# A change to a kernel

A Trainium2 kernel in raw Bass. Each change is traced through the code before it is run; then its result is given, and at the end why.

## The inputs

From the reference program:

~~~python
D_MODEL = 1024
BATCH = 1
SEQ = 512
DEPTH = 1
GRID_W = 64
CTX_LEN = 256
MIX_WIDTH = D_MODEL
POOL_WIDTH = MIX_WIDTH // 2
N_POOL_GROUPS = 4
POOL_GROUP_DIM = POOL_WIDTH // N_POOL_GROUPS
POOL_WINDOWS = (2, 4, 8, 16)
ATTN_WIDTH = MIX_WIDTH - POOL_WIDTH
N_HEADS = 8
HEAD_DIM = ATTN_WIDTH // N_HEADS
NA_KH = 8
NA_KW = 16
NA_QB = 16
NA_KB = 32
NA_NCB = GRID_W // NA_QB
D_FF = 4 * D_MODEL
N_MOD = 6
EPS = 1e-6
N_MEM = 256
MLA_HEADS = 4
QK_NOPE = 128
QK_ROPE = 64
QK_HEAD = QK_NOPE + QK_ROPE
V_HEAD = 128
Q_LORA = 384
KV_LORA = 256
ROPE_THETA = 10000.0
Q_BLOCK = 128
HG_HEADS = 4
HG_DK = 128
HG_DV = 128
HG_CHUNK = 64
MEM_HEADS = 4
MEM_HEAD_DIM = 128
MLA_WIDTH = MLA_HEADS * V_HEAD
HG_KWIDTH = HG_HEADS * HG_DK
HG_WIDTH = HG_HEADS * HG_DV
MEM_WIDTH = MEM_HEADS * MEM_HEAD_DIM
MIX_WIDTH_2 = MLA_WIDTH + HG_WIDTH + MEM_WIDTH
D_FF_2 = -(-8 * D_MODEL // (3 * 256)) * 256
IN_WIDTH = Q_LORA + KV_LORA + QK_ROPE + 2 * HG_KWIDTH + 2 * HG_WIDTH + MEM_WIDTH
def setup_inputs(seed=0):
    out = dict(first_inputs(seed))
    for name, value in second_inputs(seed + 1).items():
        if name != "x":
            out[name + "_2"] = value
    return out
def setup_inputs(seed=0):
    import zlib
    import numpy as np
    out = dict(_drawn_inputs(seed))
    spreads = {}
    factors = {'rpb': 8.0,
     'q_a_norm_2': 3.98,
     'mla_q_norm_2': 4.108,
     'mla_k_norm_2': 4.073,
     'hg_lb_logits_2': 8.0,
     'hg_out_norm_2': 4.307,
     'mem_q_norm_2': 3.57,
     'mla_out_norm_2': 3.622,
     'mem_out_norm_2': 3.83,
     'norm_ffn_2': 2.766}
    for name, (base, spread) in spreads.items():
        noise = np.random.default_rng([zlib.crc32(name.encode()), seed]).standard_normal(out[name].shape)
        drawn = base * np.exp(spread * noise) if base else spread * noise
        out[name] = __import__('jax').numpy.asarray(drawn.astype(out[name].dtype))
    for name, factor in factors.items():
        out[name] = (out[name] * factor).astype(out[name].dtype)
    return out
~~~

## The kernel

This version passes the check below. Parts that the changes do not touch are left out, as marked.

~~~python
from contextlib import ExitStack
import numpy as np
import concourse.bass as bass
from concourse import mybir
F32 = mybir.dt.float32
F32R = mybir.dt.float32r
U8 = mybir.dt.uint8
I32 = mybir.dt.int32
ALU = mybir.AluOpType
ACT = mybir.ActivationFunctionType
AX = mybir.AxisListType.X
EPS = 1e-6
NEG = -1e30
NRAW = 4
NHL = 3
AHEAD = 2
CB = 8
VEC = {}
def _vec_layout():
    at = 0
    for name, n in (("b_mod", 48), ("g_pre_mix", 8), ("g_post_mix", 8), ("g_pre_mlp", 8), ("g_post_mlp", 8),
                    ("pool_scale", 4), ("norm_mix_2", 8), ("norm_mem_2", 8), ("q_a_norm_2", 3),
                    ("kv_a_norm_2", 2), ("mla_q_n", 1), ("mla_q_r", 1), ("mla_k_n", 1), ("mla_k_r", 1),
                    ("lb0", 4), ("lb1", 4), ("hg_out_norm_2", 4), ("mem_q", 1), ("mem_k", 1),
                    ("mla_out_norm_2", 4), ("mem_out_norm_2", 4), ("norm_ffn_2", 8), ("cc", 16)):
        VEC[name] = (at, n)
        at += n
    return at
NVEC = _vec_layout()
O_ID, O_PERM, O_NA, O_CAUSAL, O_INVF, NCST = 0, 128, 256, 1024, 1152, 1153
def plan_weights():
    plan = []
    def tile(name, m, ks, raw=False):
        plan.extend((name, k, m, raw) for k in ks)
    def wide(name, m0, ks):
        plan.extend((name, k, m0 + j, False) for k in ks for j in range(4))
    for m in range(16):
        tile("w_mod", m, range(8), True)
    nxt = 16
    for m in range(12):
        tile("w_in", m, range(8))
        for _ in range(3 if m < 8 else 2):
            tile("w_mod", nxt, range(8), True)
            nxt += 1
    assert nxt == 48
    wide("w_in", 12, range(8))
    for m in range(8):
        tile("w_out", m, range(8))
    for half in range(2):
        for m in range(16):
            tile("w_mlp_in", 16 * half + m, range(8))
        for m in range(8):
            tile("w_mlp_out", m, range(16 * half, 16 * half + 16))
    for m in range(4):
        tile("w_mem_kv_2", m, range(8))
    wide("w_mem_kv_2", 4, range(8))
    for m in (22, 23, 24, 25):
        tile("w_in_2", m, range(8))
    for m in range(3):
        tile("w_in_2", m, range(8))
    for m in (4, 5, 0, 1, 2, 3):
        tile("w_uq_2", m, range(3))
    plan.extend([None] * 6)
    for m in range(3, 6):
        tile("w_in_2", m, range(8))
    for m in range(4):
        tile("w_ukv_2", m, range(2))
    wide("w_ukv_2", 4, range(2))
    for m in (6, 7, 8, 9, 10, 11, 12, 13, 18, 19, 20, 21):
        tile("w_in_2", m, range(8))
    wide("w_in_2", 14, range(8))
    for m in range(8):
        tile("w_out_2", m, range(12))
    for half in range(2):
        for m in range(11):
            tile("w_gate_2", 11 * half + m, range(8))
            tile("w_up_2", 11 * half + m, range(8))
        for m in range(8):
            tile("w_down_2", m, range(11 * half, 11 * half + 11))
    assert len(plan) % CB == 0
    for c in range(0, len(plan), CB):
        assert len({b[3] for b in plan[c:c + CB] if b}) == 1
    return plan
PLAN = plan_weights()
NCHUNK = len(PLAN) // CB
class Eng:
    def __init__(self, e, sem):
        self.e, self.sem, self.n, self.seen = e, sem, 0, {}
    def wait(self, *toks):
        for t in toks:
            if t is None:
                continue
            if isinstance(t, list):
                self.wait(*t)
                continue
            sem, val = t
            if self.seen.get(sem.name, 0) < val:
                self.e.wait_ge(sem, val)
                self.seen[sem.name] = val
    def sig(self, ins):
        self.n += 1
        ins.then_inc(self.sem, 1)
        return (self.sem, self.n)
class Slot:
    def __init__(self, ap):
        self.ap, self.free, self.held = ap, [], False
    def take(self):
        assert not self.held
        self.held = True
        return self.free
    def give(self, *toks):
        assert self.held
        self.held = False
        self.free = list(toks)
class Ring:
    def __init__(self, slots):
        self.slots, self.i = slots, 0
    def next(self):
        s = self.slots[self.i % len(self.slots)]
        self.i += 1
        return s
def build(nc, xt, xn, ctxt, memt, pos, wall, vec, cst, invc, hmask, rpbg, poolw, out, dbg=None):
    ctx = ExitStack()
    with ctx:
        uid = [0]
        def sb(stack, name, shape, dt=F32):
            uid[0] += 1
            return stack.enter_context(nc.sbuf_tensor(f"{name}_{uid[0]}", shape, dt))
        def sem(name):
            return ctx.enter_context(nc.semaphore(name))
        T = Eng(nc.tensor, sem("s_pe"))
        V = Eng(nc.vector, sem("s_dve"))
        A = Eng(nc.scalar, sem("s_act"))
        G = Eng(nc.gpsimd, sem("s_pool"))
        S = Eng(nc.sync, sem("s_sp"))
        def op(E, waits, ins):
            E.wait(*waits)
            return E.sig(ins(E.e))
        dsem = [0]
        def dma(E, waits, pairs):
            E.wait(*waits)
            dsem[0] += 1
            s = sem(f"s_dma{dsem[0]}")
            for dst, src in pairs:
                E.e.dma_start(dst, src).then_inc(s, 16)
            return (s, 16 * len(pairs))
        def view(ap, off, dims):
            return bass.AP(ap.tensor, ap.offset + off, [list(ap.ap[0])] + dims)
# ... lines 149 to 152 left out
        hH = sb(ctx, "hH", [128, 8, 512], F32R)
        hL = sb(ctx, "hL", [128, 8, 512], F32R)
        vecs = sb(ctx, "vecs", [128, NVEC])
        cs = sb(ctx, "cst", [128, NCST])
        ones = sb(ctx, "ones", [128, 128])
        eps = sb(ctx, "eps", [128, 1])
        mod = sb(ctx, "mod", [128, 48, 2])
        coef = sb(ctx, "coef", [128, 5, 8])
# ... lines 161 to 164 left out
        banks = [Slot(ctx.enter_context(nc.psum_tensor(f"bank{i}", [128, 512], F32))[:, :]) for i in range(8)]
        LIN = Ring(banks[0:4])
        SC = Ring(banks[4:7])
        PT = Ring(banks[2:4])
        OUTB = Ring(banks[0:2])
        STAT = banks[7]
        def vc(name, j=0):
            at = VEC[name][0] + j
            return vecs[:, at:at + 1]
        def vcs(name):
            at, n = VEC[name]
            return vecs[:, at:at + n]
        ident = cs[:, O_ID:O_ID + 128]
        perm = cs[:, O_PERM:O_PERM + 128]
        class Stream:
            def __init__(self):
                self.sems = [sem(f"s_raw{i}") for i in range(NRAW)]
                self.raw_free = [[] for _ in range(NRAW)]
                self.hl_free = [[] for _ in range(NHL)]
                self.loaded, self.ready, self.slot = {}, {}, {}
                self.issued = self.prepared = self.nsplit = self.at = 0
                self.last = [[] for _ in range(NCHUNK)]
            def is_raw(self, c):
                return PLAN[c * CB][3]
            def load(self, c):
                assert c == self.issued
                s = c % NRAW
                S.wait(*self.raw_free[s])
                nc.sync.dma_start(raw[s][:, :], wall[c]).then_inc(self.sems[s], 16)
                self.loaded[c] = (self.sems[s], 16 * (c // NRAW + 1))
                self.issued += 1
            def freed(self, c, toks):
                self.raw_free[c % NRAW] = toks
                self.freed_set.add(c)
                while self.issued < NCHUNK and (self.issued - NRAW) in self.freed_set:
                    self.load(self.issued)
            def begin(self):
                self.freed_set = set()
                for c in range(NRAW):
                    self.load(c)
            def prepare(self, c):
# ... lines 206 to 221 left out
                self.freed(c, [rounded, rest])
            def block(self, name, k, m, width=1):
                while PLAN[self.at] is None:
                    self.at += 1
                assert PLAN[self.at][:3] == (name, k, m), (PLAN[self.at], name, k, m)
                c, p = divmod(self.at, CB)
                self.at += width
                while self.prepared <= min(c + AHEAD, NCHUNK - 1) and self.can_prepare(c):
                    self.prepare(self.prepared)
                ends = self.at % CB == 0 or PLAN[self.at] is None
                lo, hi = p * 128, (p + width) * 128
                if self.is_raw(c):
                    return raw[c % NRAW][:, lo:hi], None, self.ready[c], c if ends else None
                h = self.slot[c]
                return wH[h][:, lo:hi], wL[h][:, lo:hi], self.ready[c], c if ends else None
            def can_prepare(self, c):
                p = self.prepared
                if p not in self.loaded:
                    assert p > c
                    return False
                if self.is_raw(p) or p == c:
                    return True
                return sum(not self.is_raw(x) for x in range(c, p + 1)) <= NHL
            def used(self, c, tok):
                if self.is_raw(c):
                    self.freed(c, [tok])
                else:
                    self.hl_free[self.slot[c]] = [tok]
        W = Stream()
        def products(o, w_h, w_l, x_h, x_l, first, last):
            nc.tensor.matmul(o, w_h, x_h, start=first, stop=False)
            nc.tensor.matmul(o, w_h, x_l, start=False, stop=False)
            return nc.tensor.matmul(o, w_l, x_h, start=False, stop=last)
        def linear(name, m, ks, xs, outs):
            tok = None
            for n, k in enumerate(ks):
                w_h, w_l, ready, ends = W.block(name, k, m)
                T.wait(ready)
                for x, o in zip(xs, outs):
                    x_h, x_l, xt_ = x(k)
                    T.wait(xt_)
                    mm = products(o, w_h, w_l, x_h, x_l, n == 0, n == len(ks) - 1)
                if ends is not None or n == len(ks) - 1:
                    tok = T.sig(mm)
                if ends is not None:
                    W.used(ends, tok)
            return tok
        def linear_rows(name, m0, ks, tiles, outs):
            for n, k in enumerate(ks):
                w_h, w_l, ready, ends = W.block(name, k, m0, 4)
                T.wait(ready)
                for x, o in zip(tiles, outs):
                    x_h, x_l, xt_ = x(k)
                    T.wait(xt_)
                    nc.tensor.matmul(o, x_h, w_h, start=n == 0, stop=False)
                    nc.tensor.matmul(o, x_h, w_l, start=False, stop=False)
                    mm = nc.tensor.matmul(o, x_l, w_h, start=False, stop=n == len(ks) - 1)
                if ends is not None or n == len(ks) - 1:
                    tok = T.sig(mm)
                if ends is not None:
                    W.used(ends, tok)
            return tok
        def rest_of(E, src, high, low, toks):
            return op(E, toks, lambda e: e.tensor_tensor(low, src, high.bitcast(F32), ALU.subtract))
        def split(src, high, low, toks, war=(), E1=None, E2=None):
            a = op(E1 or A, [*toks, *war],
                   lambda e: e.activation(high, src, ACT.Copy) if (E1 or A) is A else e.tensor_copy(high, src))
            b = rest_of(E2 or G, src, high, low, [*toks, a, *war])
            return [a, b]
        class Squares:
            def __init__(self, n, E=None):
                self.slot = acc.next()
                self.war = self.slot.take()
                self.n, self.tok, self.E = n, None, E or G
                self.ap = self.slot.ap[:, 0:n]
            def add(self, src, toks):
                if self.tok is None:
                    self.tok = op(A, [*toks, *self.war], lambda e: e.activation(self.ap, src, ACT.Square))
                    return self.tok
                t = tmp.next()
                war = t.take()
                q = t.ap[:, 0:self.n]
                a = op(A, [*toks, *war], lambda e: e.activation(q, src, ACT.Square))
                self.tok = op(self.E, [a, self.tok],
                              lambda e: e.tensor_tensor(self.ap, self.ap, q, ALU.add))
                t.give(self.tok)
                return a
        def inv_rms(parts, n, features):
            war = STAT.take()
            T.wait(*war)
            for i, (sq, rows, toks) in enumerate(parts):
                T.wait(*toks)
                mm = nc.tensor.matmul(STAT.ap[:, 0:n], ones[rows[0]:rows[1], :], sq,
                                      start=i == 0, stop=i == len(parts) - 1)
            summed = T.sig(mm)
            r = rsr.next()
            war = r.take()
            rs = r.ap[:, 0:n]
            ln = op(A, [summed, *war], lambda e: e.activation(rs, STAT.ap[:, 0:n], ACT.Ln,
                                                              bias=eps[:, 0:1], scale=1.0 / features))
            STAT.give(ln)
            ex = op(A, [ln], lambda e: e.activation(rs, rs, ACT.Exp, scale=-0.5))
            return r, rs, ex, summed
        def norm_tiles(srcs, rs, rs_tok, gain, dst, toks, war=(), shift=None):
            done = []
            for j, src in enumerate(srcs):
                t = tmp.next()
                tw = t.take()
                n = src.shape[-1]
                f = t.ap[:, 0:n]
                if shift is None:
                    a = op(V, [rs_tok, *toks[j], *tw], lambda e: e.scalar_tensor_tensor(
                        out=f, in0=src, scalar=gain(j), in1=rs, op0=ALU.mult, op1=ALU.mult))
                else:
                    a = op(V, [rs_tok, *toks[j], *tw], lambda e: e.tensor_tensor(f, src, rs, ALU.mult))
                    a = op(A, [a], lambda e: e.activation(f, f, ACT.Identity, bias=shift(j), scale=gain(j)))
                high, low = dst(j)
                if j % 2:
                    d = split(f, high, low, [a], war, V, G)
                else:
                    d = split(f, high, low, [a], war, A, V)
                t.give(*d)
                done.append(d)
            return done
        def attention(items, scale):
            P = Ring([Slot(sb(ast, "P", [128, 512])[:, :]) for _ in range(3)])
            PTs = Ring([Slot(sb(ast, "PTs", [128, 512])[:, :]) for _ in range(2)])
            st = [dict() for _ in items]
            def scores(i):
                it, b = items[i], SC.next()
                st[i]["bank"] = b
                T.wait(*b.take(), *it["toks"])
                for lhsT, rhs, c0, c1, first, last in it["s"]:
                    mm = nc.tensor.matmul(b.ap[:, c0:c1], lhsT, rhs, start=first, stop=last)
                st[i]["s"] = T.sig(mm)
            def softmax(i):
                it, b = items[i], st[i]["bank"]
                w = it["w"]
                ready = [st[i]["s"]]
                for c0, c1, term, tt in it["add"]:
                    o = b.ap[:, c0:c1]
                    if len(term.shape) == 3:
                        o = o.rearrange("p (a b) -> p a b", b=term.shape[-1])
                    ready = [op(V, [*ready, *tt], lambda e: e.tensor_tensor(o, o, term, ALU.add))]
                sm = small.next()
                war = sm.take()
                mx = op(V, [*ready, *war], lambda e: e.tensor_reduce(sm.ap[:, 0:1], b.ap[:, 0:w], AX, ALU.max,
                                                                     negate=True))
                if scale != 1.0:
                    mx = op(V, [mx], lambda e: e.tensor_scalar(sm.ap[:, 0:1], sm.ap[:, 0:1], scale, None,
                                                               ALU.mult))
                p = P.next()
                pw = p.take()
                ex = op(A, [mx, *pw], lambda e: e.activation(p.ap[:, 0:w], b.ap[:, 0:w], ACT.Exp,
                                                             bias=sm.ap[:, 0:1], scale=scale,
                                                             accum_out=sm.ap[:, 1:2]))
                b.give(ex, mx)
                rc = op(V, [ex], lambda e: e.reciprocal(sm.ap[:, 2:3], sm.ap[:, 1:2]))
                nm = op(G, [ex, rc], lambda e: e.tensor_scalar(p.ap[:, 0:w], p.ap[:, 0:w], sm.ap[:, 2:3],
                                                               None, ALU.mult))
                sm.give(nm, rc)
                st[i]["p"], st[i]["nm"] = p, nm
            def turn(i):
                it, p = items[i], st[i]["p"]
                w = it["w"]
                b = PT.next()
                T.wait(*b.take(), st[i]["nm"])
                for c in range(0, w, 128):
                    mm = nc.tensor.transpose(b.ap[:, c:c + 128], p.ap[:, c:c + 128], ident)
                tr = T.sig(mm)
                p.give(tr)
                q = PTs.next()
                qw = q.take()
                E = A if i % 2 else V
                cp = op(E, [tr, *qw], lambda e: e.activation(q.ap[:, 0:w], b.ap[:, 0:w], ACT.Copy)
                        if E is A else e.tensor_copy(q.ap[:, 0:w], b.ap[:, 0:w]))
                b.give(cp)
                st[i]["q"], st[i]["cp"] = q, cp
            def values(i):
                it, q = items[i], st[i]["q"]
                o, war = it["out"]()
                T.wait(st[i]["cp"], *war, *it["vtoks"])
                for n, v in enumerate(it["v"]):
                    mm = nc.tensor.matmul(o, v, q.ap[:, 128 * n:128 * n + 128], start=n == 0,
                                          stop=n == len(it["v"]) - 1)
                pv = T.sig(mm)
                q.give(pv)
                if it["after"]:
                    it["after"](pv)
            n = len(items)
            for i in range(n + 3):
                if i < n:
                    scores(i)
                    softmax(i)
                if 0 <= i - 2 < n:
                    turn(i - 2)
                if 0 <= i - 3 < n:
                    values(i - 3)
        t_vec = dma(S, [], [(vecs[:, :], vec)])
        st1 = ExitStack()
        hcH = sb(st1, "hcH", [128, 8, 256], F32R)
        hcL = sb(st1, "hcL", [128, 8, 256], F32R)
        xin = ExitStack()
        xq = sb(xin, "xq", [128, 8, 512])
        t_x = [dma(S, [], [(xq[:, 4 * i:4 * i + 4, :], xt[:, 4 * i:4 * i + 4, :])]) for i in range(2)]
        W.begin()
        t_cst = dma(A, [], [(cs[:, :], cst)])
        xc = sb(xin, "xc", [128, 8, 256])
        t_c = dma(A, [], [(xc[:, :, :], ctxt)])
        t_xn = dma(A, [], [(xT[:, :, :], xn)])
        t_one = op(V, [], lambda e: e.memset(ones[:, :], 1.0))
        t_eps = op(V, [], lambda e: e.memset(eps[:, :], EPS))
        T.wait(t_one)
        A.wait(t_eps)
        t_cc = op(A, [t_vec], lambda e: e.activation(vcs("cc"), vcs("cc"), ACT.Silu))
        nc.scalar.preload_act_table_set("natural_log_exp_and_others")
        V.wait(t_vec)
        G.wait(t_vec)
        cc = vcs("cc")
        def mod_tile(m, o):
            for k in range(8):
                w, _, ready, ends = W.block("w_mod", k, m)
                T.wait(ready, t_cc)
                mm = nc.tensor.matmul(o, w, cc[:, 2 * k:2 * k + 2], start=k == 0, stop=k == 7)
            tok = T.sig(mm)
            W.used(ends, tok)
            return tok
        def mod_out(m0, m1, b, tok):
            bm = vcs("b_mod")[:, m0:m1]
            return op(V, [tok], lambda e: e.tensor_tensor(
                mod[:, m0:m1, :], b.ap[:, 0:2 * (m1 - m0)].rearrange("p (m a) -> p m a", a=2),
                view(bm, 0, [[1, m1 - m0], [0, 2]]), ALU.add))
        sq = Squares(512, V)
        for j in range(8):
            sq.add(xq[:, j, :], [t_x[j // 4]])
        sqc = Squares(256, V)
        for j in range(8):
            sqc.add(xc[:, j, :], [t_c])
        r1, rs1, t_rs1, u1 = inv_rms([(sq.ap, (0, 128), [sq.tok])], 512, 1024)
        sq.slot.give(u1)
        r2, rs2, t_rs2, u2 = inv_rms([(sqc.ap, (0, 128), [sqc.tok])], 256, 1024)
        sqc.slot.give(u2)
        b = LIN.next()
        T.wait(*b.take())
        for m in range(16):
            tok = mod_tile(m, b.ap[:, 2 * m:2 * m + 2])
        t_mod = mod_out(0, 16, b, tok)
        b.give(t_mod)
        gp = vcs("g_pre_mix")
        t_co = op(V, [t_mod], lambda e: e.scalar_tensor_tensor(
            out=coef[:, 0, :], in0=mod[:, 8:16, 0], scalar=1.0, in1=gp, op0=ALU.add, op1=ALU.mult))
        t_co = op(V, [t_mod], lambda e: e.scalar_tensor_tensor(
            out=coef[:, 1, :], in0=mod[:, 8:16, 1], scalar=1.0, in1=gp, op0=ALU.add, op1=ALU.mult))
        A.wait(t_co)
        t_h = norm_tiles([xq[:, j, :] for j in range(8)], rs1, t_rs1, lambda j: coef[:, 0, j:j + 1],
                         lambda j: (hH[:, j, :], hL[:, j, :]), [[t_x[j // 4]] for j in range(8)],
                         shift=lambda j: mod[:, j, 0:1])
        r1.give(*t_h[-1], *t_h[-2])
        t_hc = norm_tiles([xc[:, j, :] for j in range(8)], rs2, t_rs2, lambda j: coef[:, 1, j:j + 1],
                          lambda j: (hcH[:, j, :], hcL[:, j, :]), [[t_c]] * 8,
                          shift=lambda j: mod[:, j, 1:2])
        r2.give(*t_hc[-1], *t_hc[-2])
        X = lambda k: (hH[:, k, :], hL[:, k, :], t_h[k])
        XC = lambda k: (hcH[:, k, :], hcL[:, k, :], t_hc[k])
        xin.close()
        stage = [(E.sem, E.n) for E in (V, A, G)]
        for E in (V, A, G):
# ... lines 489 to 494 left out
        vC = sb(st1, "vC", [128, 2, 512])
        pst = ExitStack()
        up = sb(pst, "up", [128, 4, 528])
        pa = Ring([Slot(sb(pst, "pa", [128, 528])[:, :]) for _ in range(2)])
        icn = sb(pst, "icn", [128, 4, 512])
        pw = sb(pst, "pw", [128, 4, 128])
        t_pw = dma(A, [], [(pw[:, :, :], poolw), (icn[:, :, :], invc.partition_broadcast(128))])
        t_pad = [op(G, [], lambda e: e.memset(up[:, :, 0:8], 0.0)),
                 op(G, [], lambda e: e.memset(up[:, :, 520:528], 0.0))]
        mb = banks[7]
        mb_m0 = 16
        nxt = 16
        t_mods = []
        T.wait(*mb.take())
        t_u, t_q, t_k = [], [], []
        for m in range(12):
            b = LIN.next()
            T.wait(*b.take())
            if m < 8:
                tok = linear("w_in", m, range(8), [X], [b.ap])
            else:
                b2 = LIN.next()
                T.wait(*b2.take())
                tok = linear("w_in", m, range(8), [X, XC], [b.ap, b2.ap[:, 0:256]])
# ... lines 519 to 523 left out
            elif m < 8:
                e_ = op(A, [tok], lambda e: e.activation(qT[:, m - 4, :], b.ap, ACT.Copy, scale=0.125))
                t_q.append(e_)
            else:
                e_ = op(A, [tok], lambda e: e.activation(kT[:, m - 8, :], b.ap, ACT.Copy))
                e2 = op(A, [tok], lambda e: e.activation(kcT[:, m - 8, :], b2.ap[:, 0:256], ACT.Copy))
                b2.give(e2)
                t_k.append([e_, e2])
            b.give(e_)
            for _ in range(3 if m < 8 else 2):
                tok = mod_tile(nxt, mb.ap[:, 2 * (nxt - mb_m0):2 * (nxt - mb_m0) + 2])
                nxt += 1
        t_mod2 = mod_out(16, 48, mb, tok)
        mb.give(t_mod2)
        vb = [banks[i] for i in (0, 1, 2, 3, 4, 5)]
        for b in vb:
            T.wait(*b.take())
        tl = [lambda k, i=i: (hH[:, k, 128 * i:128 * i + 128], hL[:, k, 128 * i:128 * i + 128], t_h[k])
              for i in range(4)]
        tl += [lambda k, i=i: (hcH[:, k, 128 * i:128 * i + 128], hcL[:, k, 128 * i:128 * i + 128], t_hc[k])
               for i in range(2)]
        t_proj = linear_rows("w_in", 12, range(8), tl, [b.ap for b in vb])
        t_v = []
        for i, b in enumerate(vb):
            dst = vE[:, i, :] if i < 4 else vC[:, i - 4, :]
            E = A if i % 2 else V
            e_ = op(E, [t_proj], lambda e: e.activation(dst, b.ap, ACT.Copy) if E is A
                    else e.tensor_copy(dst, b.ap))
            b.give(e_)
            t_v.append(e_)
        t_vo = dma(G, t_v[0:4], [(vO[64 * h:64 * h + 64, i, :], vE[64 - 64 * h:128 - 64 * h, i + h, :])
                                 for i in range(3) for h in range(2)])
        t_mix = [None] * 8
        for g, w in enumerate((2, 4, 8, 16)):
            cur, cw, L, step = up[:, g, :], [t_u[g], *t_pad], 528, 1
# ... lines 559 to 575 left out
            t2 = op(G, [t1], lambda e: e.tensor_tensor(t.ap, t.ap, up[:, g, 8:520], ALU.subtract))
            b = LIN.next()
            T.wait(*b.take(), t2, t_pw)
            tok = T.sig(nc.tensor.matmul(b.ap, pw[:, g, :], t.ap, start=True, stop=True))
            t.give(tok)
            t = tmp.next()
            e_ = op(A, [tok, *t.take()], lambda e: e.activation(t.ap, b.ap, ACT.Copy, scale=vc("pool_scale", g)))
            b.give(e_)
            d = split(t.ap, hH[:, g, :], hL[:, g, :], [e_], [t_proj])
            t.give(*d)
            t_mix[g] = d
        pst.close()
        stage = [(E.sem, E.n) for E in (T, V, A, G)]
        for E in (V, A, G):
            E.wait(*stage)
        ast = ExitStack()
        bra = Ring([Slot(sb(ast, "bra", [128, 720])) for _ in range(2)])
        bms = Ring([Slot(sb(ast, "bms", [128, 3, 256])) for _ in range(2)])
        bsem = sem("s_bias")
        bias_n = [0]
        BM = {}
        def bias(h):
            s = bra.next()
            G.wait(*s.take())
            for i in range(16):
                nc.gpsimd.dma_start(s.ap[8 * i:8 * i + 8, 0:713],
                                    bass.AP(rpbg.tensor, rpbg.offset + 945 * h + 15 * i, [[1, 8], [1, 713]])
                                    ).then_inc(bsem, 16)
            bias_n[0] += 256
            t_ld = (bsem, bias_n[0])
            m = bms.next()
            war = m.take()
            toks = []
            for n, j0 in enumerate((16, 8, 0)):
                src = s.ap[:, :].rearrange("p (j f) -> p j f", f=15)[:, 16 - j0:48 - j0, 0:8][:, ::-1, ::-1]
                toks.append(op(V, [t_ld, t_cst, *war], lambda e: e.tensor_tensor(
                    m.ap[:, n, :].rearrange("p (j f) -> p j f", f=8), src,
                    cs[:, O_NA + 256 * n:O_NA + 256 * n + 256].rearrange("p (j f) -> p j f", f=8), ALU.add)))
            s.give(*toks)
            BM[h] = (m, toks)
        items = []
        KS = (0, 64, 192, 256)
        state = {}
        for h in range(8):
            r0 = 64 * (h % 2)
            for nb in range(4):
                ks = KS[nb]
                s_ = [(qT[r0:r0 + 64, h // 2, 128 * nb:128 * nb + 128], kT[r0:r0 + 64, h // 2, ks:ks + 256],
                       0, 256, True, True),
                      (qT[r0:r0 + 64, h // 2, 128 * nb:128 * nb + 128], kcT[r0:r0 + 64, h // 2, :],
                       256, 512, True, True)]
                src = [(vE, ks // 128 + i) if ks % 128 == 0 else (vO, (ks - 64) // 128 + i) for i in range(2)]
                v_ = [a[:, i, 64 * h:64 * h + 64] for a, i in src]
                v_ += [vC[:, i, 64 * h:64 * h + 64] for i in range(2)]
                def out_(h=h, nb=nb, r0=r0):
                    war = []
                    if h % 2 == 0 and nb == 0:
                        state["o"] = OUTB.next()
                        war = state["o"].take()
                    return state["o"].ap[r0:r0 + 64, 128 * nb:128 * nb + 128], war
                def after_(pv, h=h, nb=nb):
                    if h % 2 == 0 or nb < 3:
                        return
                    b = state["o"]
                    t = tmp.next()
                    e_ = op(A, [pv, *t.take()], lambda e: e.activation(
                        t.ap.rearrange("p (r c) -> p c r", c=64), b.ap.rearrange("p (c r) -> p c r", r=8),
                        ACT.Copy))
                    b.give(e_)
                    d = split(t.ap, hH[:, 4 + h // 2, :], hL[:, 4 + h // 2, :], [e_], [t_proj])
                    t.give(*d)
                    t_mix[4 + h // 2] = d
                items.append(dict(s=s_, toks=[t_q[h // 2], *t_k[h // 2], t_cst], w=512, v=v_,
                                  vtoks=[*t_v, t_vo], out=out_, after=after_,
                                  add=None, h=h, n=(0, 1, 1, 2)[nb]))
        class Adds:
            def __init__(self, it, last):
                self.it, self.last = it, last
            def __iter__(self):
                h, n = self.it["h"], self.it["n"]
                if h not in BM:
                    bias(h)
                m, toks = BM[h]
                yield 0, 256, m.ap[:, n, :], toks
                if self.last:
                    m.give((V.sem, V.n))
        for i, it in enumerate(items):
            it["add"] = Adds(it, i % 4 == 3)
        attention(items, 1.0)
        ast.close()
        st1.close()
        def linear_out(name, ks, xs, dst, war):
            sq = Squares(512)
            toks = []
            for m in range(8):
                b = LIN.next()
                T.wait(*b.take())
                tok = linear(name, m, ks, [xs], [b.ap])
                e_ = op(A, [tok, *war], lambda e: e.activation(dst[:, m, :], b.ap, ACT.Copy))
                e2 = sq.add(b.ap, [tok])
                b.give(e_, e2)
                toks.append([e_])
            return toks, sq
        def add_norm(y, toks, sq, c, t_res):
            r, rs, t_rs, u = inv_rms([(sq.ap, (0, 128), [sq.tok])], 512, 1024)
            sq.slot.give(u)
            done = []
            for j in range(8):
                a = op(V, [t_rs, *toks[j]], lambda e: e.scalar_tensor_tensor(
                    out=y[:, j, :], in0=y[:, j, :], scalar=coef[:, c, j:j + 1], in1=rs, op0=ALU.mult,
                    op1=ALU.mult))
                done.append([op(V if j % 2 else G, [a, *t_res[j]],
                                lambda e: e.tensor_tensor(xT[:, j, :], xT[:, j, :], y[:, j, :], ALU.add))])
            r.give(a)
            return done
        st2 = ExitStack()
        y = sb(st2, "y", [128, 8, 512])
        stage = [(E.sem, E.n) for E in (T, V, A, G)] + [t_vo]
        for E in (T, V, A, G):
            E.wait(*stage)
        t_cg = op(V, [t_mod2], lambda e: e.tensor_tensor(coef[:, 2, :], mod[:, 16:24, 0], vcs("g_post_mix"), ALU.mult))
        t_cg = op(V, [t_mod2], lambda e: e.scalar_tensor_tensor(
            out=coef[:, 3, :], in0=mod[:, 32:40, 0], scalar=1.0, in1=vcs("g_pre_mlp"), op0=ALU.add, op1=ALU.mult))
        t_cg = op(V, [t_mod2], lambda e: e.tensor_tensor(coef[:, 4, :], mod[:, 40:48, 0], vcs("g_post_mlp"), ALU.mult))
        V.wait(t_cg)
        A.wait(t_cg)
        MX = lambda k: (hH[:, k, :], hL[:, k, :], t_mix[k])
        t_y, sq = linear_out("w_out", range(8), MX, y, [])
        t_wo = (T.sem, T.n)
        t_r = add_norm(y, t_y, sq, 2, [[t_xn]] * 8)
        def residual_norm(t_r, gain, shift, war, n=512):
            sq = Squares(512, V)
            for j in range(8):
                sq.add(xT[:, j, :], t_r[j])
            r, rs, t_rs, u = inv_rms([(sq.ap, (0, 128), [sq.tok])], 512, 1024)
            sq.slot.give(u)
            t = norm_tiles([xT[:, j, :] for j in range(8)], rs, t_rs, gain,
                           lambda j: (hH[:, j, :], hL[:, j, :]), t_r, war, shift)
            r.give(*t[-1], *t[-2])
            return t
        t_h = residual_norm(t_r, lambda j: coef[:, 3, j:j + 1], lambda j: mod[:, 24 + j, 0:1], [t_wo])
        bH = sb(st2, "bH", [128, 16, 512], F32R)
        bL = sb(st2, "bL", [128, 16, 512], F32R)
        t_b = [[] for _ in range(16)]
        t_free = []
        X = lambda k: (hH[:, k, :], hL[:, k, :], t_h[k])
        for half in range(2):
            for m in range(16):
                b = LIN.next()
                T.wait(*b.take())
                tok = linear("w_mlp_in", 16 * half + m, range(8), [X], [b.ap])
# ... lines 727 to 733 left out
            XB = lambda k: (bH[:, k - 16 * half, :], bL[:, k - 16 * half, :], t_b[k - 16 * half])
# ... lines 735 to 762 left out
        for E in (T, V, A, G, S):
# ... lines 764 to 769 left out
        X = lambda k: (hH[:, k, :], hL[:, k, :], t_h[k])
        XT = [lambda k, i=i: (hH[:, k, 128 * i:128 * i + 128], hL[:, k, 128 * i:128 * i + 128], t_h[k])
              for i in range(4)]
        def project(name, m, ks, xs, n=512):
            b = LIN.next()
            T.wait(*b.take())
            return b, linear(name, m, ks, [xs], [b.ap[:, 0:n]])
        def head_norm(dst, b, tok, gain, n, war=()):
            e_ = op(A, [tok, *war], lambda e: e.activation(dst, b.ap[:, 0:n], ACT.Copy))
            t = tmp.next()
            s_ = op(A, [tok, *t.take()], lambda e: e.activation(t.ap[:, 0:n], b.ap[:, 0:n], ACT.Square))
            b.give(e_, s_)
            r, rs, t_rs, u = inv_rms([(t.ap[:, 0:n], (0, 128), [s_])], n, 128)
            t.give(u)
            d = op(V, [t_rs, e_], lambda e: e.scalar_tensor_tensor(out=dst, in0=dst, scalar=gain, in1=rs,
                                                                   op0=ALU.mult, op1=ALU.mult))
            r.give(d)
            return d
        def group_out(o4, toks, gain, m0):
            sq = Squares(512, V)
            for j in range(4):
                sq.add(o4[:, j, :], toks[j])
            r, rs, t_rs, u = inv_rms([(sq.ap, (0, 128), [sq.tok])], 512, 512)
            sq.slot.give(u)
            t = norm_tiles([o4[:, j, :] for j in range(4)], rs, t_rs, lambda j: vc(gain, j),
                           lambda j: (mix[m0][0][:, j, :], mix[m0][1][:, j, :]), toks)
            r.give(*t[-1], *t[-2])
            t_m[m0:m0 + 4] = t
# ... lines 798 to 800 left out
        ast = sm_
# ... lines 802 to 806 left out
        sq = Squares(256, V)
# ... lines 808 to 814 left out
        XM = lambda k: (hmH[:, k, :], hmL[:, k, :], t_hm[k])
        XMT = [lambda k, i=i: (hmH[:, k, 128 * i:128 * i + 128], hmL[:, k, 128 * i:128 * i + 128], t_hm[k])
# ... lines 817 to 824 left out
        tok = linear_rows("w_mem_kv_2", 4, range(8), XMT, [b.ap for b in vb])
# ... lines 826 to 832 left out
        for E in (V, A, G):
# ... lines 834 to 842 left out
            def out_(m=m):
                def f(nb):
                    war = []
                    if nb == 0:
                        st["o"] = OUTB.next()
                        war = st["o"].take()
                    return st["o"].ap[:, 128 * nb:128 * nb + 128], war
                return f
            def after_(nb):
                def f(pv):
                    if nb < 3:
                        return
                    b = st["o"]
                    e_ = op(A, [pv], lambda e: e.activation(o4[:, m, :], b.ap, ACT.Copy))
                    b.give(e_)
                    tl[m] = [e_]
                return f
            return out_(), after_
        t_oM = [None] * 4
        items = []
# ... lines 863 to 874 left out
        for E in (T, V, A, G, S):
# ... lines 876 to 879 left out
        ast = sl
# ... lines 881 to 885 left out
        war = [tp[0].take(), tp[1].take()]
# ... lines 887 to 889 left out
        TWO_PI = 6.283185307179586
# ... lines 891 to 893 left out
        MAGIC = 12582912.0
        LIM = 3.1415925
# ... lines 896 to 910 left out
        nc.scalar.preload_act_table_set("natural_log_exp_and_others")
        def rope(dst, tok):
            b = LIN.next()
            T.wait(*b.take(), tok, t_cst)
            sw = T.sig(nc.tensor.matmul(b.ap, perm, dst, start=True, stop=True))
            t = tmp.next()
            x1 = op(V, [sw, t_sin, *t.take()], lambda e: e.tensor_tensor(t.ap, b.ap, sinT[:, :], ALU.mult))
            b.give(x1)
            x2 = op(V, [sw, t_cos], lambda e: e.tensor_tensor(dst, dst, cosT[:, :], ALU.mult))
            x3 = op(V, [x1, x2], lambda e: e.tensor_tensor(dst, dst, t.ap, ALU.add))
            t.give(x3)
            return x3
# ... lines 923 to 942 left out
        CQ = lambda k: (cH[:, k, :], cL[:, k, :], t_c[k])
# ... lines 944 to 970 left out
        for E in (V, A, G):
# ... lines 972 to 979 left out
        CK = lambda k: (cH[:, k, :], cL[:, k, :], t_c[k])
        b, tok = project("w_in_2", 5, range(8), X)
# ... lines 982 to 1003 left out
        tok = linear_rows("w_ukv_2", 4, range(2),
                          [lambda k, i=i: (cH[:, k, 128 * i:128 * i + 128], cL[:, k, 128 * i:128 * i + 128], t_c[k])
                           for i in range(4)], [b.ap for b in vb])
# ... lines 1007 to 1013 left out
        for E in (V, A, G):
# ... lines 1015 to 1017 left out
        items = []
# ... lines 1019 to 1034 left out
        for E in (T, V, A, G, S):
# ... lines 1036 to 1087 left out
        tok = t_proj = linear_rows("w_in_2", 14, range(8), XT, [b.ap for b in vb])
# ... lines 1089 to 1094 left out
        PX = Ring([Slot(sb(sg, "PX", [128, 2, 512])) for _ in range(1)])
        AA = Ring([Slot(sb(sg, "AA", [128, 512])) for _ in range(2)])
        EE = Ring([Slot(sb(sg, "EE", [128, 512])) for _ in range(3)])
        KX = Ring([Slot(sb(sg, "KX", [128, 512])) for _ in range(1)])
        SS = Ring([Slot(sb(sg, "SS", [128, 3, 128])) for _ in range(1)])
# ... lines 1100 to 1108 left out
            def level(l, lhs, rhs, toks):
                b = LIN.next()
                T.wait(*b.take(), *toks)
                for c in range(4):
                    mm = nc.tensor.matmul(b.ap[:, 128 * c:128 * c + 128], lhs[:, 128 * c:128 * c + 128],
                                          rhs[:, 128 * c:128 * c + 128], start=True, stop=True)
                tok = T.sig(mm)
                t = op(V, [tok, t_a, t_hm8], lambda e: e.copy_predicated(four(aa.ap[:, :]), msk(l), four(b.ap)))
                b.give(t)
                return tok, t
# ... lines 1119 to 1193 left out
        for E in (T, V, A, G, S):
# ... lines 1195 to 1197 left out
        MM = lambda k: (mix[k // 4 * 4][0][:, k % 4, :], mix[k // 4 * 4][1][:, k % 4, :], t_m[k])
# ... lines 1199 to 1206 left out
        for E in (V, A, G):
# ... lines 1208 to 1211 left out
        X = lambda k: (hH[:, k, :], hL[:, k, :], t_h[k])
# ... lines 1213 to 1215 left out
        for half in range(2):
# ... lines 1217 to 1227 left out
            XB = lambda k: (bH[:, k - 11 * half, :], bL[:, k - 11 * half, :], t_b[k - 11 * half])
# ... lines 1229 to 1267 left out
def _feature_major(a):
    return np.ascontiguousarray(a.T.reshape(-1, 128, a.shape[0]).transpose(1, 0, 2))
def _columns(v):
    return np.ascontiguousarray(v).reshape(-1, 128).T
# ... lines 1272 to 1283 left out
    mats.update(w_in_2=w2, w_uq_2=uq, w_ukv_2=ukv)
# ... lines 1285 to 1303 left out
    rpbg = np.ascontiguousarray(rp[:, ::-1, ::-1]).reshape(8, 945)
# ... lines 1305 to 1311 left out
def kernel(**inputs):
    import concourse.bacc as bacc
    from concourse.bass_utils import run_bass_kernel_spmd as run
    nc = bacc.Bacc("TRN2", target_bir_lowering=False, num_devices=1)
    arrays = _arrays({k: np.asarray(v) for k, v in inputs.items()})
    aps = {k: nc.dram_tensor(f"in_{k}", a.shape, mybir.dt.from_np(a.dtype), kind="ExternalInput").ap()
           for k, a in arrays.items()}
    out = nc.dram_tensor("out_x", (128, 8, 512), F32, kind="ExternalOutput").ap()
    build(nc, *aps.values(), out)
    r = run(nc, [{f"in_{k}": a for k, a in arrays.items()}], core_ids=[0])
    y = r.results[0]["out_x"]
    return np.ascontiguousarray(y.transpose(1, 0, 2).reshape(1024, 512).T)[None]
~~~

## The check

Each version is built for the chip and then run in the instruction-level simulator with its race detector on. The run must end, and the outputs must be finite and agree with the reference within bounds. A version can fail by a data race, a semaphore race, a deadlock, NaN or inf, wrong values, a read of memory that it has not written, or a refusal by the build. The simulator fills memory that was never written with NaN and refuses most reads of bytes that still belong to an earlier tile. The race detector takes semaphore waits and drains, with what follows from them, as order. Queue order serves between TensorE's matmuls and transposes, except in the row-tile case below; on another engine it does not order a compute instruction's write after an earlier compute instruction's read, whatever the distance. It also counts as data races, when nothing orders them, two engines on one PSUM bank and 32-partition quadrant, reads included; two matmuls from different row tiles of one tiling mode into one bank and quadrant; and two Pool instructions in which different Q7 cores both read or both write the same 16 partitions, the cores being counted from each operand's start partition. A wait on an engine's compute instruction covers its earlier compute instructions. Most reads of SBUF or PSUM bytes last written under another tensor's name are refused, padding included.

## Change 1, to the kernel above

~~~diff
--- before.py
+++ after.py
@@ -36,16 +36,20 @@
         plan.extend((name, k, m0 + j, False) for k in ks for j in range(4))
     for m in range(16):
         tile("w_mod", m, range(8), True)
-    nxt = 16
+    late = iter([(sec, k) for sec in range(2, 6) for k in range(8)])
+    def mod_rows():
+        sec, k = next(late)
+        plan.extend(("w_mod", k, 8 * sec + j, True) for j in range(8))
     for m in range(12):
         tile("w_in", m, range(8))
-        for _ in range(3 if m < 8 else 2):
-            tile("w_mod", nxt, range(8), True)
-            nxt += 1
-    assert nxt == 48
+        mod_rows()
     wide("w_in", 12, range(8))
+    for _ in range(16):
+        mod_rows()
     for m in range(8):
         tile("w_out", m, range(8))
+        if m < 4:
+            mod_rows()
     for half in range(2):
         for m in range(16):
             tile("w_mlp_in", 16 * half + m, range(8))
@@ -248,6 +252,31 @@
                 else:
                     self.hl_free[self.slot[c]] = [tok]
         W = Stream()
+        macc = sb(ctx, "macc", [128, 1024])
+        late = dict(n=0, tok=None, war=None, out=[None] * 6)
+        cc = vcs("cc")
+        def mod_rows():
+            sec, k = 2 + late["n"] // 8, late["n"] % 8
+            late["n"] += 1
+            w, _, ready, ends = W.block("w_mod", k, 8 * sec, 8)
+            ck = cc[:, 2 * k:2 * k + 1]
+            if k == 0:
+                t = op(V, [ready, t_cc, late["war"]], lambda e: e.tensor_scalar(macc[:, :], w, ck, None, ALU.mult))
+            else:
+                t = op(V, [ready, late["tok"]], lambda e: e.scalar_tensor_tensor(
+                    out=macc[:, :], in0=w, scalar=ck, in1=macc[:, :], op0=ALU.mult, op1=ALU.add))
+            late["tok"] = t
+            W.used(ends, t)
+            if k == 7:
+                T.wait(*STAT.take(), t)
+                for j in range(8):
+                    mm = nc.tensor.matmul(STAT.ap[:, j:j + 1], macc[:, 128 * j:128 * j + 128], ones[:, 0:1],
+                                          start=True, stop=True)
+                late["war"] = T.sig(mm)
+                d = op(V, [late["war"]], lambda e: e.tensor_tensor(
+                    mod[:, 8 * sec:8 * sec + 8, 0], STAT.ap[:, 0:8], vcs("b_mod")[:, 8 * sec:8 * sec + 8], ALU.add))
+                STAT.give(d)
+                late["out"][sec] = d
         def products(o, w_h, w_l, x_h, x_l, first, last):
             nc.tensor.matmul(o, w_h, x_h, start=first, stop=False)
             nc.tensor.matmul(o, w_h, x_l, start=False, stop=False)
@@ -343,7 +372,7 @@
                 t.give(*d)
                 done.append(d)
             return done
-        def attention(items, scale):
+        def attention(items, scale, tick=None):
             P = Ring([Slot(sb(ast, "P", [128, 512])[:, :]) for _ in range(3)])
             PTs = Ring([Slot(sb(ast, "PTs", [128, 512])[:, :]) for _ in range(2)])
             st = [dict() for _ in items]
@@ -377,7 +406,7 @@
                                                              accum_out=sm.ap[:, 1:2]))
                 b.give(ex, mx)
                 rc = op(V, [ex], lambda e: e.reciprocal(sm.ap[:, 2:3], sm.ap[:, 1:2]))
-                nm = op(G, [ex, rc], lambda e: e.tensor_scalar(p.ap[:, 0:w], p.ap[:, 0:w], sm.ap[:, 2:3],
+                nm = op(V, [ex, rc], lambda e: e.tensor_scalar(p.ap[:, 0:w], p.ap[:, 0:w], sm.ap[:, 2:3],
                                                                None, ALU.mult))
                 sm.give(nm, rc)
                 st[i]["p"], st[i]["nm"] = p, nm
@@ -392,7 +421,7 @@
                 p.give(tr)
                 q = PTs.next()
                 qw = q.take()
-                E = A if i % 2 else V
+                E = A if i % 4 else V
                 cp = op(E, [tr, *qw], lambda e: e.activation(q.ap[:, 0:w], b.ap[:, 0:w], ACT.Copy)
                         if E is A else e.tensor_copy(q.ap[:, 0:w], b.ap[:, 0:w]))
                 b.give(cp)
@@ -417,6 +446,8 @@
                     turn(i - 2)
                 if 0 <= i - 3 < n:
                     values(i - 3)
+                if tick:
+                    tick(i)
         t_vec = dma(S, [], [(vecs[:, :], vec)])
         st1 = ExitStack()
         hcH = sb(st1, "hcH", [128, 8, 256], F32R)
@@ -437,7 +468,6 @@
         nc.scalar.preload_act_table_set("natural_log_exp_and_others")
         V.wait(t_vec)
         G.wait(t_vec)
-        cc = vcs("cc")
         def mod_tile(m, o):
             for k in range(8):
                 w, _, ready, ends = W.block("w_mod", k, m)
@@ -457,14 +487,14 @@
         sqc = Squares(256, V)
         for j in range(8):
             sqc.add(xc[:, j, :], [t_c])
+        b = LIN.next()
+        T.wait(*b.take())
+        for m in range(16):
+            tok = mod_tile(m, b.ap[:, 2 * m:2 * m + 2])
         r1, rs1, t_rs1, u1 = inv_rms([(sq.ap, (0, 128), [sq.tok])], 512, 1024)
         sq.slot.give(u1)
         r2, rs2, t_rs2, u2 = inv_rms([(sqc.ap, (0, 128), [sqc.tok])], 256, 1024)
         sqc.slot.give(u2)
-        b = LIN.next()
-        T.wait(*b.take())
-        for m in range(16):
-            tok = mod_tile(m, b.ap[:, 2 * m:2 * m + 2])
         t_mod = mod_out(0, 16, b, tok)
         b.give(t_mod)
         gp = vcs("g_pre_mix")
@@ -501,11 +531,6 @@
         t_pw = dma(A, [], [(pw[:, :, :], poolw), (icn[:, :, :], invc.partition_broadcast(128))])
         t_pad = [op(G, [], lambda e: e.memset(up[:, :, 0:8], 0.0)),
                  op(G, [], lambda e: e.memset(up[:, :, 520:528], 0.0))]
-        mb = banks[7]
-        mb_m0 = 16
-        nxt = 16
-        t_mods = []
-        T.wait(*mb.take())
         t_u, t_q, t_k = [], [], []
         for m in range(12):
             b = LIN.next()
@@ -530,11 +555,7 @@
                 b2.give(e2)
                 t_k.append([e_, e2])
             b.give(e_)
-            for _ in range(3 if m < 8 else 2):
-                tok = mod_tile(nxt, mb.ap[:, 2 * (nxt - mb_m0):2 * (nxt - mb_m0) + 2])
-                nxt += 1
-        t_mod2 = mod_out(16, 48, mb, tok)
-        mb.give(t_mod2)
+            mod_rows()
         vb = [banks[i] for i in (0, 1, 2, 3, 4, 5)]
         for b in vb:
             T.wait(*b.take())
@@ -589,29 +610,36 @@
         for E in (V, A, G):
             E.wait(*stage)
         ast = ExitStack()
-        bra = Ring([Slot(sb(ast, "bra", [128, 720])) for _ in range(2)])
+        bra = Ring([Slot(sb(ast, "bra", [128, 2, 720])) for _ in range(2)])
         bms = Ring([Slot(sb(ast, "bms", [128, 3, 256])) for _ in range(2)])
-        bsem = sem("s_bias")
+        bsem = [sem("s_bias0"), sem("s_bias1")]
         bias_n = [0]
         BM = {}
+        loaded = {}
+        def bias_load(g):
+            r = bra.next()
+            S.wait(*r.take())
+            for i in range(16):
+                nc.sync.dma_start(r.ap[8 * i:8 * i + 8, :, 0:713],
+                                  bass.AP(rpbg.tensor, rpbg.offset + 1890 * g + 15 * i, [[1, 8], [945, 2], [1, 713]])
+                                  ).then_inc(bsem[g % 2], 16)
+            loaded[g] = (r, (bsem[g % 2], 256 * (g // 2 + 1)))
         def bias(h):
-            s = bra.next()
-            G.wait(*s.take())
-            for i in range(16):
-                nc.gpsimd.dma_start(s.ap[8 * i:8 * i + 8, 0:713],
-                                    bass.AP(rpbg.tensor, rpbg.offset + 945 * h + 15 * i, [[1, 8], [1, 713]])
-                                    ).then_inc(bsem, 16)
-            bias_n[0] += 256
-            t_ld = (bsem, bias_n[0])
+            if h == 0:
+                bias_load(0)
+            s, t_ld = loaded[h // 2]
+            if h % 2 == 0 and h < 6:
+                bias_load(h // 2 + 1)
             m = bms.next()
             war = m.take()
             toks = []
             for n, j0 in enumerate((16, 8, 0)):
-                src = s.ap[:, :].rearrange("p (j f) -> p j f", f=15)[:, 16 - j0:48 - j0, 0:8][:, ::-1, ::-1]
+                src = s.ap[:, h % 2, :].rearrange("p (j f) -> p j f", f=15)[:, 16 - j0:48 - j0, 0:8][:, ::-1, ::-1]
                 toks.append(op(V, [t_ld, t_cst, *war], lambda e: e.tensor_tensor(
                     m.ap[:, n, :].rearrange("p (j f) -> p j f", f=8), src,
                     cs[:, O_NA + 256 * n:O_NA + 256 * n + 256].rearrange("p (j f) -> p j f", f=8), ALU.add)))
-            s.give(*toks)
+            if h % 2:
+                s.give(*toks)
             BM[h] = (m, toks)
         items = []
         KS = (0, 64, 192, 256)
@@ -661,10 +689,10 @@
                     m.give((V.sem, V.n))
         for i, it in enumerate(items):
             it["add"] = Adds(it, i % 4 == 3)
-        attention(items, 1.0)
+        attention(items, 1.0, lambda i: mod_rows() if i % 2 == 0 and i < 32 else None)
         ast.close()
         st1.close()
-        def linear_out(name, ks, xs, dst, war):
+        def linear_out(name, ks, xs, dst, war, tick=None):
             sq = Squares(512)
             toks = []
             for m in range(8):
@@ -675,6 +703,8 @@
                 e2 = sq.add(b.ap, [tok])
                 b.give(e_, e2)
                 toks.append([e_])
+                if tick:
+                    tick(m)
             return toks, sq
         def add_norm(y, toks, sq, c, t_res):
             r, rs, t_rs, u = inv_rms([(sq.ap, (0, 128), [sq.tok])], 512, 1024)
@@ -693,15 +723,16 @@
         stage = [(E.sem, E.n) for E in (T, V, A, G)] + [t_vo]
         for E in (T, V, A, G):
             E.wait(*stage)
-        t_cg = op(V, [t_mod2], lambda e: e.tensor_tensor(coef[:, 2, :], mod[:, 16:24, 0], vcs("g_post_mix"), ALU.mult))
-        t_cg = op(V, [t_mod2], lambda e: e.scalar_tensor_tensor(
+        MX = lambda k: (hH[:, k, :], hL[:, k, :], t_mix[k])
+        t_y, sq = linear_out("w_out", range(8), MX, y, [], lambda m: mod_rows() if m < 4 else None)
+        t_wo = (T.sem, T.n)
+        t_cg = op(V, late["out"][2:], lambda e: e.tensor_tensor(coef[:, 2, :], mod[:, 16:24, 0], vcs("g_post_mix"),
+                                                               ALU.mult))
+        t_cg = op(V, [], lambda e: e.scalar_tensor_tensor(
             out=coef[:, 3, :], in0=mod[:, 32:40, 0], scalar=1.0, in1=vcs("g_pre_mlp"), op0=ALU.add, op1=ALU.mult))
-        t_cg = op(V, [t_mod2], lambda e: e.tensor_tensor(coef[:, 4, :], mod[:, 40:48, 0], vcs("g_post_mlp"), ALU.mult))
+        t_cg = op(V, [], lambda e: e.tensor_tensor(coef[:, 4, :], mod[:, 40:48, 0], vcs("g_post_mlp"), ALU.mult))
         V.wait(t_cg)
         A.wait(t_cg)
-        MX = lambda k: (hH[:, k, :], hL[:, k, :], t_mix[k])
-        t_y, sq = linear_out("w_out", range(8), MX, y, [])
-        t_wo = (T.sem, T.n)
         t_r = add_norm(y, t_y, sq, 2, [[t_xn]] * 8)
         def residual_norm(t_r, gain, shift, war, n=512):
             sq = Squares(512, V)
~~~

### Trace

1. The diff, hunk by hunk.
- `plan_weights`: late w_mod goes row-wise, 8 blocks per entry: 12 in the w_in loop, 16 after `wide`, 4 inside w_out.
- New `macc` [128,1024], dict `late`, `mod_rows()`: V reads raw slots, T writes STAT (bank 7), V writes `mod`.
- `attention` gets `tick`; `nm` moves G to V; the copy engine becomes `A if i % 4 else V`.
- `cc` is defined earlier; the 16 `mod_tile` calls move ahead of the two `inv_rms`.
- `mb` on bank 7 and `t_mod2` are removed; `mod_rows()` is called per m.
- `bra` becomes [128,2,720] x 2, with two semaphores; loads move from the gpsimd queue to `nc.sync`.
- `linear_out` gets `tick`; `t_cg` moves behind it.

2. Do plan and calls agree? The plan has 12+16+4 = 32 entries, equal to 4 sections x 8 k. The w_in loop calls 12 times. The tick `i % 2 == 0 and i < 32` over i = 0..34 gives 16. w_out gives m = 0..3, after each tile, as in the plan. Each entry is exactly one chunk of 8, since tiles are 8 blocks and the wide group is 32, so `lo, hi` = 0, 1024 and `ends` is c every time. The total remains 256 late w_mod blocks. Packing is in `_arrays`, left out; it is not judged.

3. Arithmetic of `mod_rows`. At n=0, sec=2, k=0: `macc = w * cc[:, 0:1]`. At n=7, k=7, the scalar is `cc[:, 14:15]`. Each matmul of a 128-column block of `macc` against `ones[:, 0:1]` sums over partitions, which is the old `w.T @ cc` for column 0. At n=31, sec=5, k=7 it writes mod[:, 40:48, 0]. Column 1 of tiles 16..47 is no longer written; the printed readers use `mod[:, 16:24, 0]`, `32:40, 0`, `40:48, 0` and `24 + j, 0:1`. The values hold.

4. Ordering around `macc` and STAT. k=1..7 wait on `late["tok"]`. T waits on t of k=7. The next k=0 waits on `late["war"]`, the matmul signal, which follows both the reads and the previous writes. The eight matmuls start=True into distinct columns; by the Trainium skill's PSUM page, start clears bits, not data, so columns 0..6 survive. STAT is taken with T waiting on its last free tokens, and given with V's read. Attention uses banks 0-6, so bank 7 has no second user. `ones` is covered by `T.wait(t_one)`. Raw slots are released by `W.used(ends, t)` with V's token, on which S waits before reloading. No hole is found here.

5. Stream progress. With NRAW=4, chunk c+4 loads once c is freed; raw chunks free on use, others on prepare. At `block` of c all of c-4 and earlier are freed, so `assert p > c` holds. Every wait names an instruction emitted earlier, so no cycle arises, bias loads on S included. How `prepare` sets `ready` for raw chunks is left out; T used it before, and V waits on the same value.

6. `nm` on V waits for [ex, rc], and T waits for `nm` before the transposes. The copy reads a PT bank after `tr` and frees it with `cp`. The moved `inv_rms` calls take STAT in turn. These close.

7. Bias source and semaphores. g=3, i=15: the last element is 5670 + 225 + 7 + 945 + 712 = 7559, inside 8*945 = 7560. bsem[0] gets 16 x 16 = 256 for g=0 and 512 after g=2; bsem[1] likewise for g=1 and 3. g=2 is issued in bias(2), into bra slot 0, which bias(1) gave; S waits on those V tokens, and V had already waited for 256. No wait can be met by another group's increments. The slot is not held at that take either, since `if h % 2: s.give(*toks)` ran at h=1; g=3 takes slot 1 after bias(3).

8. Who orders the first loads after the previous owners of those bytes? `bra` is the first tensor of `ast`, opened straight after `pst.close()`. `pst` held `up` (4*528*4 = 8448 bytes per partition), two `pa` (2112 each), `icn` and `pw`. Both stacks start above `vC`, so bra slot 0 at 0..5759 and slot 1 at 5760..11519 fall over `up` and `pa` with stack-like reuse. The printed barrier is `stage = [(E.sem, E.n) for E in (T, V, A, G)]` followed by `for E in (V, A, G): E.wait(*stage)`. S is not in it. Formerly the loads were `nc.gpsimd.dma_start` behind `G.wait`, so the barrier covered them.

9. Does S pick up equivalent order elsewhere? bias(0) calls `bias_load(0)` and then `bias_load(1)`; `S.wait(*r.take())` has an empty list both times, as the slots are fresh. The last S wait before that comes from `load`: the wide w_in chunks c0..c3 are freed at prepare, so S waits on `[rounded, rest]` of c3 and loads c3+4. The split of c3 is emitted during `linear_rows`, ahead of the pooling code. The first attention tick, which would free another raw chunk, comes after softmax(0), hence after both bias loads. No token of the pooling stage reaches S.

10. What can be pending? Pooling instructions follow `t_proj` in program order, such as `op(G, [t1], ... ALU.subtract)` reading `up[:, g, 8:520]`, and the pool matmul. S can issue the 32 bias DMAs as soon as c3's split is done, while T still runs the wide products. The DMA writes into `up` bytes are then unordered with G's reads of `up`, and may really land before them. Some pooling lines (559 to 575) are left out, but the printed G subtract alone is a reader. Queue order on S gives nothing against G.

11. Remaining places. `t_cg` waits on `late["out"][2:]`, four V tokens; the next two ops on V come after that wait; `V.wait(t_cg)` and `A.wait(t_cg)` cover the coef and mod readers. SBUF grows by 4096 for `macc` and 5760 for `bra`; the whole total cannot be formed from the printed lines.

12. Weighing: the weight plan, accumulation and semaphores close. The sync-queue bias loads write bytes that the pooling stage still uses, with no wait between, and this holds on every schedule as an unordered pair. The forecast is a data race between the bias DMA into `bra` and pooling accesses of `up`. A refusal of a read of overwritten bytes is the less likely first report.

Verdict before the run: it fails with a data race (chance of passing: 6 in 100).

### Result

The version failed with a data race.

~~~text
RaceCondition: Single-core race (core 0)
READ(up_45) without proper synchronization with prior op WRITE(bra_50) that updates s_bias0 to 16, but this READ only waited on s_bias0 >= 0. The prior op is SDMA packets on HWDGE queue of SP (qSPDynamicHW) engines 0,1,2,3,4,5,6,7 (#51 on engine 0).
Prior Instruction I-1424 :  SP DMACopy out=[dt.float32@bra_50_set:[[1440, 8], [720, 2], [1, 713]]] in=[dt.float32@in_rpbg_set:[[1, 8], [945, 2], [1, 713]]] queue=qSPDynamicHW mode=Copy oob_is_err=True cce_op=AluOpType.bypass single_packet=False ant_dge_precooked=True  update:S[s_bias0]+=16
Current Instruction I-1332 :  PL TensorTensor wait:S[s_pool]>=11 out=[dt.float32@pa_46_set:[[528, 128], [1, 527]]] in=[dt.float32@up_45_set:[[2112, 128], [1, 527]], dt.float32@up_45_set+1:[[2112, 128], [1, 527]]] op=AluOpType.add  update:S[s_pool]++1
~~~

## Trying a fix

Steps 8 to 10 found it: `bra_50`, written by SP instruction I-1424 (`s_bias0` += 16), reuses `up_45`, which Pool add I-1332 reads into `pa_46` after `s_pool` >= 11. The barrier behind `pst.close()` omits S; adding it there covers both first loads.

~~~diff
--- before.py
+++ after.py
@@ -608,5 +608,5 @@
         pst.close()
         stage = [(E.sem, E.n) for E in (T, V, A, G)]
-        for E in (V, A, G):
+        for E in (V, A, G, S):
             E.wait(*stage)
         ast = ExitStack()
~~~

S now waits for the last signals of T, V, A and G, and hence for every printed user of `up`, `pa`, `icn` and `pw`, before any bias load. All those signals are emitted earlier and need only weight chunks already loaded, so no cycle arises. No memory is added. Later `bra` loads already wait on V. The remaining risk is a second fault in the left-out lines or in the new accumulation, hidden by this first report. Chance of passing: 88 in 100.

The patched version passed the check.

The pass confirms that the check finds no race once S takes the pooling barrier; the patched version was not run on a chip. It cures the fault and keeps every part of the change. It gives up the overlap of the first two bias loads with the pooling stage. The add that the message names stands in the left-out pooling lines, so "every printed user" did not reach it; the wait on G's last signal covers it all the same, since a wait on an engine's compute instruction covers its earlier compute instructions. No other printed place needs mending.

## Why change 1 failed

A buffer opened on the bytes of a closed stack needs its first writer ordered after the old users. Here the barrier at the closing gives that order, but only to the engines that wait in it; S waits neither there nor on any other token of the pooling stage, and a fresh slot's empty wait adds nothing. Before the change the loads were `nc.gpsimd.dma_start` behind the barrier that G takes.

A chip is exposed too: the engines run independently and DMA waits happen on the issuing sequencer, by the Trainium skill's DMA page. S could overwrite `up` before Pool reads it. Not run on a chip.

The trace in hindsight. Steps 8 to 10 decided it, and they hold. Recounted: `bra` slots of 5760 bytes against 8448 for `up`, 32 early DMAs, and a last source element of 7559 inside 7560.

Step 8 guessed stack-like reuse of the bytes; the message settles it. Step 10 relied on the printed subtract as reader because the pooling lines are partly left out; the message names an add of the same stage and engine instead. The patched version also leaves no open doubt under this check about the weight plan, STAT, `macc` and the space growth.

To carry over. When DMA loads move to another issuing engine, check that this engine is in the barrier that guards the reused bytes, or is ordered after their old users by another wait; an empty wait on a fresh slot orders nothing against the buffers of the closed stack beneath it.
